# A change to a kernel

A Trainium2 kernel in raw Bass. Each change is traced through the code before it is run; then its result is given, and at the end why.

## The inputs

From the reference program:

~~~python
D_MODEL = 1024
BATCH = 1
SEQ = 512
DEPTH = 2
MEM_LEN = 256
DA_HEADS = 8
DA_HEAD_DIM = 64
DA_V_DIM = 2 * DA_HEAD_DIM
DA_WIDTH = DA_HEADS * DA_V_DIM
QK_WIDTH = DA_HEADS * 2 * DA_HEAD_DIM
LAMBDA_INIT_SCALE = 0.1
CONV_WIDTH = 512
CONV_K = 3
MEM_HEADS = 4
MEM_HEAD_DIM = 128
MEM_WIDTH = MEM_HEADS * MEM_HEAD_DIM
N_BRANCH = 3
ROPE_THETA = 10000.0
Q_BLOCK = 128
N_EXPERTS = 16
N_GROUPS = 4
EXPERTS_PER_GROUP = N_EXPERTS // N_GROUPS
TOP_K = 2
D_FF_EXPERT = 512
EXPERT_BLOCK = 128
LN_EPS = 1e-5
RMS_EPS = 1e-5
DEEPNORM_ALPHA = (2 * DEPTH) ** 0.25
DEEPNORM_BETA = (8 * DEPTH) ** -0.25
IN_SIZES = (QK_WIDTH, QK_WIDTH, DA_WIDTH, CONV_WIDTH, CONV_WIDTH, CONV_WIDTH, MEM_WIDTH, N_BRANCH * D_MODEL)
IN_COLS = sum(IN_SIZES)
IN_SPLITS = tuple(sum(IN_SIZES[:i + 1]) for i in range(len(IN_SIZES) - 1))
DEPTH_2 = 1
RWKV_WIDTH = D_MODEL // 2
RWKV_HEAD = 64
RWKV_HEADS = RWKV_WIDTH // RWKV_HEAD
DECAY_RANK = 64
AAA_RANK = 64
GATE_RANK = 128
LNX_EPS = 64e-5
def setup_inputs(seed=0):
    out = dict(first_inputs(seed))
    for name, value in second_inputs(seed + 1).items():
        if name != "x":
            out[name + "_2"] = value
    return out
def setup_inputs(seed=0):
    import zlib
    import numpy as np
    out = dict(_drawn_inputs(seed))
    spreads = {}
    factors = {'lambda_q1': 5.809,
     'lambda_q2': 4.24,
     'lambda_k2': 4.194,
     'diff_subln_g': 8.0,
     'router_bias': 6.678,
     'b_gate_2': 8.0,
     'rwkv_w2_2': 8.0,
     'rwkv_lnx_b_2': 4.518,
     's5_a_re_2': 200.0,
     's5_b_glu_2': 8.0,
     'ffn_conv_b_2': 3.472,
     's5_a_im_2': 34.576,
     's5_b_re_2': 47.888,
     's5_b_im_2': 47.624,
     's5_c_re_2': 47.864,
     's5_c_im_2': 48.096,
     's5_log_step_2': 37.2}
    for name, (base, spread) in spreads.items():
        noise = np.random.default_rng([zlib.crc32(name.encode()), seed]).standard_normal(out[name].shape)
        drawn = base * np.exp(spread * noise) if base else spread * noise
        out[name] = __import__('jax').numpy.asarray(drawn.astype(out[name].dtype))
    for name, factor in factors.items():
        out[name] = (out[name] * factor).astype(out[name].dtype)
    return out
~~~

## The kernel

This version passes the check below. Parts that the changes do not touch are left out, as marked.

~~~python
from contextlib import ExitStack, nullcontext
import math
import numpy as np
import concourse.bass as bass
from concourse import mybir
F32 = mybir.dt.float32
I32 = mybir.dt.int32
ALU = mybir.AluOpType
ACT = mybir.ActivationFunctionType
AX = mybir.AxisListType.X
P = 128
SEQ = 512
D = 1024
KT = D // P
TT = SEQ // P
DEPTH = 2
HEADS = 8
MEM = 256
MEM_HEADS = 4
CONV = 512
CT = CONV // P
E_N = 16
# ... lines 23 to 36 left out
def constants():
    i = np.arange(P)
    chunk = i // 32
# ... lines 40 to 46 left out
    tables = {
# ... lines 48 to 60 left out
    rows = np.stack([np.broadcast_to(t % 32 != 0, (P, SEQ)), np.broadcast_to(t, (P, SEQ))], 1)
# ... lines 62 to 71 left out
class Columns:
    def __init__(self, widths):
        self.at, n = {}, 0
        for name, w in widths:
            self.at[name] = (n, n + w)
            n += w
        self.total = n
PARAM_WIDTHS = []
for _l in range(DEPTH):
    PARAM_WIDTHS += [(f"subln{_l}", 1), (f"conv_w{_l}", 3 * CT), (f"ln1_g{_l}", KT), (f"ln1_b{_l}", KT),
                     (f"ln2_g{_l}", KT), (f"ln2_b{_l}", KT)]
PARAM_WIDTHS += [("router_bias", E_N), ("norm_mix_pre", KT), ("norm_mix_post", KT), ("norm_ffn_pre", KT),
                 ("norm_ffn_post", KT), ("b_gate", 16), ("shift_mu", 14), ("w0", CT), ("a0", CT), ("k_k", CT),
                 ("k_a", CT), ("r_k", CT), ("lnx_w", CT), ("lnx_b", CT), ("s5_re", 16), ("s5_im", 16),
# ... lines 86 to 91 stand in the diff
def is_split(name):
    return name[0] in SPLIT or name[0] == "in2" and name[2] != 4
# ... lines 94 to 103 left out
    return out
def unfilled(name):
# ... lines 106 to 114 stand in the diff
                names.append(("br_attn", l, half))
            elif (b, half) == (1, 0):
                names.append(("br_conv", l, 0))
# ... lines 118 to 134 left out
def is_overflow(name):
    return name[0] in ("gate", "up", "down") and name[2] >= E_N
S5_STREAM = [("s5_work", 0, 0), ("s5_mats", 0, 0)] + [("s5_tables", 0, _c) for _c in range(4)]
KEPT_UNTIL = {S5_STREAM[0]: ("in2", 0, 5), S5_STREAM[1]: ("in2", 0, 5), ("br_s5", 0, 0): ("sums_out2", 0, 1)}
KEPT_UNTIL |= {("br_mem", _l, 0): ("sums_out", _l, 1) for _l in range(DEPTH)}
SECOND = [("in2", 0, j) for j in (3, 4, 1, 0, 2)] + S5_STREAM + [("glu", 0, 0), ("in2", 0, 5), ("br_rwkv", 0, 0), ("in2", 0, 6),
                                                                 ("in2", 0, 7), ("in2", 0, 8),
                                                                 ("out2", 0, 0), ("out2", 0, 1)]
SECOND += [("ffn_up", 0, _j) for _j in range(FF_T // 2)]
SECOND += [("ffn_down", 0, _j) for _j in range(6)]
# ... lines 145 to 156 left out
def place_stream(names):
    slot, earlier, filled, kept = [], [], [], {}
    last, total, turn = [None] * (RING + 3), [0] * (RING + 3), 0
# ... lines 160 to 175 left out
        last[turn] = i
# ... lines 177 to 180 left out
class Banks:
    def __init__(self, ps, full, free):
        self.ps, self.full, self.free = ps, full, free
        self.uses, self.of, self.turn = [0] * 8, {}, 0
    def plan(self, key, bank=None):
        if bank is None:
            bank, self.turn = self.turn, (self.turn + 1) % 8
        self.of[key] = (bank, self.uses[bank])
        self.uses[bank] += 1
    def bank(self, key):
        return self.ps[self.of[key][0]]
    def vacant(self, key):
        b, n = self.of[key]
        return self.free[b], n
    def full_sem(self, key):
        return self.full[self.of[key][0]]
    def made(self, key):
        b, n = self.of[key]
        return self.full[b], n + 1
    def free_sem(self, key):
        return self.free[self.of[key][0]]
# ... lines 202 to 204 left out
class Tally:
    def __init__(self, sem):
        self.sem, self.base, self.made = sem, 0, 0
    def up(self):
        self.made += 1
        return self.sem
    def at(self, n):
        return self.sem, self.base + n
    def last(self):
        return self.sem, self.made
class Machine:
    def __init__(self, nc, ctx, dram):
        self.nc, self.ctx, self.dram = nc, ctx, dram
        sb, sem = self.sb, self.sem
        self.const = sb("const", [P, len(CONST_NAMES), P])
        self.small = sb("small", [P, 64])
        self.par = sb("par", [P, PARAMS.total])
        self.wr = sb("wr", [P, KT, E_N])
        self.XT = sb("XT", [P, KT, SEQ])
        self.memT = sb("memT", [P, KT, MEM])
        self.rotary = sb("rotary", [P, 2, SEQ])
        self.cos, self.sin = self.rotary[:, 0, :], self.rotary[:, 1, :]
        self.B = [sb(f"B{i}", [P, KT, SEQ]) for i in range(6)]
        self.tmp = sb("tmp", [P, 4, SEQ])
        self.T = [self.tmp[:, i, :] for i in range(4)]
        self.v = sb("vecs", [P, 64])
        self.v2 = sb("chunk_ends", [P, 64])
        self.rt = sb("rt", [P, SEQ])
        self.s5 = sb("s5_columns", [P, 3, 16])
        self.ring = [sb(f"ring{i}", [P, 4096]) for i in range(RING)]
        self.ring += [self.B[i][:, :, :].rearrange("p a b -> p (a b)") for i in (0, 4, 5)]
        ps = [ctx.enter_context(nc.psum_tensor(f"bank{i}", [P, 512], F32)) for i in range(8)]
        self.banks = Banks(ps, [sem(f"bank_full{i}") for i in range(8)], [sem(f"bank_free{i}") for i in range(8)])
        self.ring_full = [sem(f"ring_full{i}") for i in range(RING + 3)]
        self.tallies = {}
        self.table_inputs, self.loaded, self.stored = sem("table_inputs"), sem("loaded"), sem("stored")
        self.x_loaded, self.lambdas_loaded, self.memory_loaded = sem("x_loaded"), sem("lambdas_loaded"), sem("memory_loaded")
        self.load_n = self.store_n = 0
        self.pool_dma, self.pool_n = sem("pool_dma"), 0
        self.matrix_stored = sem("matrix_stored")
        self.tables_stored, self.table_rows, self.restored = [sem("tables_stored0"), sem("tables_stored1")], sem("table_rows"), sem("restored")
        self.stream = stream_names()
        self.index = {n: i for i, n in enumerate(self.stream)}
        self.slot_at, self.earlier, self.filled = place_stream(self.stream)
        self.issued = 0
        self.last_uses = {}
        self.routed = set()
    def sb(self, name, shape, dt=F32):
        return self.ctx.enter_context(self.nc.sbuf_tensor(name, shape, dt))
    def sem(self, name):
        return self.ctx.enter_context(self.nc.semaphore(name))
# ... lines 256 to 260 left out
    def tally(self, name):
        if name not in self.tallies:
            self.tallies[name] = Tally(self.sem(name))
        return self.tallies[name]
    def landed(self, name):
        i = self.index[name]
        return self.ring_full[self.slot_at[i]], self.filled[i]
    def slot_of(self, name):
        return self.ring[self.slot_at[self.index[name]]]
    def slot_vacant(self, name):
        return self.last_uses[self.earlier[self.index[name]]]
    def last_use(self, name, key):
        b, use = self.banks.of[key]
        self.last_uses[self.index[name]] = (self.banks.full[b], use + 1)
    def issue_weights(self, block):
        @block.sync
        def _(sp):
            static = {n: i for i, n in enumerate(static_names())}
            while self.issued < len(self.stream):
# ... lines 280 to 295 left out
                slot, full = self.ring[self.slot_at[i]], self.ring_full[self.slot_at[i]]
# ... lines 297 to 342 left out
            dve.tensor_copy(ang[:, :], pos).then_inc(m.tally("dve_step").up(), 1)
            dve.wait_ge(*m.tally("dve_step").last())
            dve.tensor_scalar(ang[:, :], ang[:, :], m.small[:, INV_FREQ], None, ALU.mult).then_inc(m.tally("dve_step").up(), 1)
# ... lines 346 to 359 left out
            dve.tensor_tensor(half[:, :], half[:, :], half[:, :], ALU.mult).then_inc(m.tally("dve_step").up(), 1)
# ... lines 361 to 363 left out
    dve.tensor_scalar(k[:, :], ang[:, :], 1.0 / (2.0 * math.pi), MAGIC, ALU.mult, ALU.add).then_inc(m.tally("dve_step").up(), 1)
    dve.wait_ge(*m.tally("dve_step").last())
    dve.tensor_scalar(k[:, :], k[:, :], -MAGIC, None, ALU.add).then_inc(m.tally("dve_step").up(), 1)
    dve.wait_ge(*m.tally("dve_step").last())
    for part in (TWO_PI_1, TWO_PI_2, TWO_PI_3):
        dve.scalar_tensor_tensor(ang[:, :], k[:, :], -part, ang[:, :], ALU.mult, ALU.add).then_inc(m.tally("dve_step").up(), 1)
        dve.wait_ge(*m.tally("dve_step").last())
    dve.tensor_scalar(ang[:, :], ang[:, :], 3.1415925, -3.1415925, ALU.min, ALU.max).then_inc(m.tally("dve_step").up(), 1)
    dve.wait_ge(*m.tally("dve_step").last())
def project(m, pe, key, w, col, kts=KT, rhs=None):
    rhs = rhs or (lambda k: m.XT[:, k, :])
    pe.wait_ge(*m.banks.vacant(key))
    bank = m.banks.bank(key)
    for k in range(kts):
        ins = pe.matmul(bank[:, :], w(k, col), rhs(k), start=k == 0, stop=k == kts - 1)
    ins.then_inc(m.banks.full_sem(key), 1)
def by512(slot):
    v = slot[:, :].rearrange("p (k n) -> p k n", k=8)
    return lambda k, c: v[:, k, c * P:(c + 1) * P]
# ... lines 383 to 395 left out
class SevenProducts:
    def __init__(self, m, x, token_sums):
        self.m, self.bk, self.x, self.T = m, m.banks, x, token_sums
        self.names = []
    def chunk(self, name, banks=(0, 1, 2, 3, 4, 5)):
        n = len(self.names)
        self.names.append(name)
        for at, kind in enumerate("xzw"):
            for i in range(2):
                self.bk.plan((kind, *name, i), banks[2 * at + i])
        return n
    def key(self, kind, n, i):
        return (kind, *self.names[n], i)
# ... lines 409 to 414 left out
    def sum_tokens(self, dve):
        made, x, T = self.m.tally("token_sums"), lambda k, n: quarter(self.x, k, n), self.T
        dve.tensor_tensor(T[0], x(0, 1), x(0, 0), ALU.subtract).then_inc(made.up(), 1)
        dve.wait_ge(*made.at(1))
        dve.tensor_tensor(T[1], x(1, 1), T[0], ALU.subtract).then_inc(made.up(), 1)
        dve.tensor_tensor(T[2], x(1, 1), x(0, 1), ALU.subtract).then_inc(made.up(), 1)
        dve.wait_ge(*made.at(2))
        dve.tensor_tensor(T[3], x(1, 0), T[1], ALU.subtract).then_inc(made.up(), 1)
    def sum_weights(self, pool, n):
        m, made, w, s = self.m, self.m.tally("weight_sums"), lambda p, k: self.w(n, p, k), lambda q: self.s(n, q)
# ... lines 425 to 433 left out
    def multiply(self, pe, n, tokens_left=False, pause=None):
        m, bk, T, x = self.m, self.bk, self.T, lambda k, h: quarter(self.x, k, h)
# ... lines 436 to 443 left out
        def first():
# ... lines 445 to 514 left out
    def add_sums(self, dve, n, dest):
        m, bk = self.m, self.bk
        def upper_right():
            for i in range(2):
                dve.wait_ge(*m.tally("p6_kept").at(2 * n + i + 1))
                dve.wait_ge(*bk.made(self.key("z", n, i)))
                dve.tensor_tensor(dest(0, 1, i), self.out("z", n, i), dest(0, 1, i), ALU.add).then_inc(bk.free_sem(self.key("z", n, i)), 1)
        def corner():
            for i in range(2):
                dve.wait_ge(*m.tally("p5_kept").at(2 * n + i + 1))
                dve.wait_ge(*m.tally("p7").at(2 * n + i + 1))
                dve.tensor_tensor(dest(1, 1, i), self.out("x", n, i), dest(1, 1, i), ALU.add).then_inc(m.tally("corner").up(), 1)
        def upper_left():
            for i in range(2):
                dve.wait_ge(*m.tally("p1_kept").at(2 * n + i + 1))
                dve.wait_ge(*bk.made(self.key("w", n, i)))
                dve.tensor_tensor(dest(0, 0, i), self.out("w", n, i), dest(0, 0, i), ALU.add).then_inc(bk.free_sem(self.key("w", n, i)), 1)
        if n == 0:
            upper_left()
            corner()
            upper_right()
        else:
            upper_right()
            corner()
            upper_left()
    def finished(self, eng, n, p, i):
        if p == 0:
            eng.wait_ge(*self.bk.read_done(self.key("z", n, i)))
            eng.wait_ge(*self.bk.read_done(self.key("w", n, i)))
        else:
            eng.wait_ge(*self.m.tally("corner").at(2 * n + i + 1))
            eng.wait_ge(*self.bk.read_done(self.key("x", n, i)))
# ... lines 547 to 550 left out
def qkv(m, l):
    bk = m.banks
    raw = [m.B[3], m.B[4]]
    out = [m.B[0], m.B[1]]
    seven = SevenProducts(m, m.XT, blocks(m.B[5][:, 0:4, :], m.B[5][:, 4:8, :]))
    def dest(n):
# ... lines 557 to 559 left out
    with m.stage() as block:
# ... lines 561 to 588 left out
        def _(dve):
            def turn(n):
# ... lines 591 to 593 left out
                    dve.tensor_tensor(tile(c)[1], tile(c)[0], m.cos[:, :], ALU.mult).then_inc(m.tally("dve_step").up(), 1)
                for c in range(4):
                    dve.wait_ge(*bk.made(("rot", l, n, c)))
                    tmp = m.T[c % 2]
                    dve.tensor_tensor(tmp[:, :], bk.bank(("rot", l, n, c))[:, :], m.sin[:, :], ALU.mult).then_inc(bk.free_sem(("rot", l, n, c)), 1)
                    dve.wait_ge(*bk.read_done(("rot", l, n, c)))
                    dve.wait_ge(*m.tally("dve_step").last())
                    dve.tensor_tensor(tile(c)[1], tile(c)[1], tmp[:, :], ALU.add).then_inc(m.tally("dve_step").up(), 1)
# ... lines 602 to 609 left out
def lam_vectors(m):
    lb = m.B[4][:, 1, :].rearrange("p (n d) -> p n d", d=64)
    dots, exps = m.v[:, 2:6], m.v[:, 50:54]
    with m.stage() as block:
# ... lines 614 to 616 left out
            dve.tensor_tensor(m.T[0][:, 0:256].rearrange("p (n d) -> p n d", d=64), lb[:, 0:8:2, :], lb[:, 1:8:2, :], ALU.mult).then_inc(m.tally("dve_step").up(), 1)
# ... lines 618 to 624 left out
                dve.tensor_tensor(m.v[:, 6:7], exps[:, 2 * l + 1:2 * l + 2], exps[:, 2 * l:2 * l + 1], ALU.subtract).then_inc(m.tally("dve_step").up(), 1)
                dve.wait_ge(*m.tally("dve_step").last())
                dve.tensor_scalar(m.v[:, 47 + 2 * l:48 + 2 * l], m.v[:, 6:7], -lam_init, None, ALU.add).then_inc(m.tally("dve_step").up(), 1)
                dve.wait_ge(*m.tally("dve_step").last())
        @block.scalar
# ... lines 630 to 636 stand in the diff
    prob, mix, mixT = buf
    key = lambda what, *i: (kind + what, l, *i)
    with m.stage() as block:
        for i in range(n_u + 3):
            if i < n_u:
                for c in range(comps):
                    bk.plan(key("score", i, c), (i % 2) * 2 + c)
# ... lines 644 to 650 stand in the diff
                if i < n_u:
                    h, qb = units[i]
                    nk = keys_of(qb)
                    for c in range(comps):
                        pe.wait_ge(*bk.vacant(key("score", i, c)))
# ... lines 656 to 661 stand in the diff
                    pe.wait_ge(*m.tally("mixed_probs").at(u + 1))
                    pe.wait_ge(*bk.vacant(key("T", u)))
# ... lines 664 to 667 left out
                if i >= 3:
# ... lines 669 to 672 left out
                    if qb == 0:
                        pe.wait_ge(*bk.vacant(key("pv", h)))
# ... lines 675 to 678 left out
                    if qb == TT - 1:
                        ins.then_inc(bk.full_sem(key("pv", h)), 1)
# ... lines 681 to 694 left out
        def pv_done(eng, u):
            h, qb = units[u]
            if qb == TT - 1:
                eng.wait_ge(*bk.made(key("pv", h)))
            else:
                eng.wait_ge(*m.tally("partial_output").at(h * (TT - 1) + qb + 1))
        def finish(act, h):
            act.wait_ge(*bk.made(key("pv", h)))
            bank = bk.bank(key("pv", h))
            act.activation(out[:, h, :], bank[:, :], ACT.Copy).then_inc(bk.free_sem(key("pv", h)), 1)
        v = m.v
        @block.vector
        def _(dve):
            def maxima(i):
                nk = keys_of(units[i][1])
                for c in range(comps):
                    dve.wait_ge(*bk.made(key("score", i, c)))
# ... lines 712 to 723 left out
                dve.tensor_scalar(
                    v[:, 12 + (i % 2) * 2:12 + (i % 2) * 2 + comps], v[:, 8 + (i % 2) * 2:8 + (i % 2) * 2 + comps],
                    -scale, None, ALU.mult).then_inc(m.tally("scaled_maxima").up(), 1)
            maxima(0)
            for i in range(n_u):
# ... lines 729 to 736 left out
                dve.reciprocal(v[:, 20 + s:20 + s + comps], v[:, 16 + s:16 + s + comps]).then_inc(m.tally("dve_step").up(), 1)
                dve.wait_ge(*m.tally("dve_step").last())
                if comps == 2:
                    dve.tensor_tensor(v[:, 24:26], v[:, 20 + s:22 + s], v[:, 46 + 2 * l:48 + 2 * l], ALU.mult).then_inc(m.tally("dve_step").up(), 1)
                    dve.wait_ge(*m.tally("dve_step").last())
                    dve.tensor_scalar(m.T[0][:, 0:nk], prob[i % 2][1][:, 0:nk], v[:, 25:26], None, ALU.mult).then_inc(m.tally("dve_step").up(), 1)
# ... lines 743 to 750 left out
        def _(act):
            for i in range(n_u + 2):
                if i < n_u:
# ... lines 754 to 758 left out
                    for c in range(comps):
                        act.wait_ge(*bk.made(key("score", i, c)))
# ... lines 761 to 764 left out
                        ins.then_inc(bk.free_sem(key("score", i, c)), 1)
                    for c in range(comps):
                        act.wait_ge(*bk.read_done(key("score", i, c)))
                    act.activation(v[:, 30:31], v[:, 16 + s:17 + s], ACT.Copy).then_inc(m.tally("probs").up(), 1)
                if i >= 2:
                    u = i - 2
                    h, qb = units[u]
                    nk = keys_of(qb)
                    act.wait_ge(*bk.made(key("T", u)))
                    bank = bk.bank(key("T", u))
                    if u >= 2:
                        pv_done(act, u - 2)
# ... lines 777 to 782 stand in the diff
    q, k, v = m.B[0], m.B[1], m.B[2]
    tmp = m.B[4]
    buf = ([[tmp[:, 2 * i + c, :] for c in range(2)] for i in range(2)], [tmp[:, 4, :], tmp[:, 5, :]],
           [tmp[:, 6, :], tmp[:, 7, :]])
    def score(h, qb, c):
        rows = slice(64 * c, 64 * c + 64)
        return q[rows, h, qb * P:(qb + 1) * P], k[rows, h, 0:(qb + 1) * P]
# ... lines 790 to 803 stand in the diff
        for n in range(4):
# ... lines 805 to 812 stand in the diff
                for j in range(4 * half, 4 * half + 4):
                    pe.wait_ge(*m.tally("squares").at(j + 1))
                    pe.wait_ge(*bk.vacant(("rms", l, j)))
                    bank = bk.bank(("rms", l, j))
# ... lines 817 to 841 stand in the diff
                seven.keep_first(act, n, copy_to(place(n)))
                if n == 0:
                    for j in range(HEADS):
                        act.activation(sq[:, j, :], att[:, j, :], ACT.Square).then_inc(m.tally("squares").up(), 1)
                seven.keep_fifth(act, n, copy_to(place(n)))
                seven.keep_sixth(act, n, copy_to(place(n)))
                if n in (1, 2):
                    for h in range(4 * (n - 1), 4 * n):
# ... lines 850 to 863 stand in the diff
            dve.wait_ge(*m.tally("dve_step").last())
            def variances(half):
                for h in range(4 * half, 4 * half + 4):
                    dve.wait_ge(*bk.made(("rms", l, h)))
                    bank = bk.bank(("rms", l, h))
                    dve.tensor_scalar(sq[:, h, :], bank[:, :], 1.0 / P, RMS_EPS, ALU.mult, ALU.add).then_inc(bk.free_sem(("rms", l, h)), 1)
                    dve.wait_ge(*bk.read_done(("rms", l, h)))
                    dve.tensor_scalar(att[:, h, :], att[:, h, :], m.v[:, 32:33], None, ALU.mult).then_inc(m.tally("mean_squares").up(), 1)
# ... lines 872 to 894 stand in the diff
                dve.wait_ge(*m.tally("dve_step").last())
                dve.tensor_scalar(y, zt, w(2), None, ALU.mult).then_inc(m.tally("dve_step").up(), 1)
                dve.wait_ge(*m.tally("dve_step").last())
                dve.scalar_tensor_tensor(y[:, 1:SEQ], zt[:, 0:SEQ - 1], w(1), y[:, 1:SEQ], ALU.mult, ALU.add).then_inc(m.tally("dve_step").up(), 1)
                dve.wait_ge(*m.tally("dve_step").last())
                dve.scalar_tensor_tensor(y[:, 2:SEQ], zt[:, 0:SEQ - 2], w(0), y[:, 2:SEQ], ALU.mult, ALU.add).then_inc(m.tally("dve_step").up(), 1)
# ... lines 901 to 914 stand in the diff
    softmax_attention(m, l, "mem", MEM_HEADS, 1, lambda qb: MEM,
                      lambda h, qb, c: (m.B[5][:, h, qb * P:(qb + 1) * P], kmT[:, h, :]),
                      lambda h, kb: m.B[5][:, 6 + kb, h * P:(h + 1) * P],
                      m.B[2][:, 4:8, :], P ** -0.5, buf, False)
class S5Tables:
    def __init__(self, m):
        self.m = m
        self.t_row, V = m.rotary[:, 0, :], m.rotary[:, 1, :]
        self.col = [V[:, 16 * i:16 * i + 16] for i in range(15)]
        four = lambda a: a.rearrange("p a b -> p (a b)")
        self.cfull = m.B[4][:, 2:4, :].rearrange("p a (s c) -> p a s c", c=32)
        self.cnew = four(m.B[4][:, 4:7, :])
        self.pair = [four(m.tmp[:, 2:4, :]), four(m.B[4][:, 0:2, :])]
        self.k, self.q = m.T[0], [m.T[1], m.B[4][:, 7, :]]
        self.scratch = m.rt[:, :].rearrange("p (s c) -> p s c", c=32)
# ... lines 930 to 952 left out
    def first_angles(self, act):
# ... lines 954 to 958 left out
        act.activation(sh, t2, ACT.Sin, scale=0.5).then_inc(m.tally("s5_prepared").up(), 1)
# ... lines 960 to 1007 left out
        dve.scalar_tensor_tensor(part[2], part[2], -1.0, self.scratch, ALU.mult, ALU.subtract).then_inc(m.tally("s5_matrix").up(), 1)
# ... lines 1009 to 1029 left out
    def sines(self, act, s):
# ... lines 1031 to 1036 left out
        act.activation(cs, self.q[s % 2], ACT.Sin, scale=math.pi).then_inc(m.tally("act_step").up(), 1)
# ... lines 1038 to 1051 left out
                       13: ((COS, 11), (COS, 12), (TURN, 13)), 17: ((COS, 13), (COS, 14), (TURN, 15)), 20: ((COS, 15),)}
def merge(m, l):
# ... lines 1054 to 1067 stand in the diff
        def _(pe):
            for n in range(6):
                seven.multiply(pe, n)
                for b, j in jobs[4 * n:4 * n + 4]:
# ... lines 1072 to 1077 stand in the diff
                    else:
                        w = (("br_conv", "br_mem")[b - 1], l, 0)
                        pe.wait_ge(*m.landed(w))
                        project(m, pe, ("branch", l, b, j), by1024(m.slot_of(w)), j, CT, rhs[b])
                        if j == KT - 1:
                            m.last_use(w, ("branch", l, b, j))
        @block.scalar
        def _(act):
            for n in range(6):
                if n:
                    act.wait_ge(*bk.read_done(("branch", l, *jobs[4 * n - 1])))
# ... lines 1089 to 1097 left out
                if tables and n == 0:
                    tables.steps(act)
                    tables.first_angles(act)
                if tables:
                    for s in SINES_BESIDE_BRANCH[n]:
                        tables.sines(act, s)
        @block.vector
        def _(dve):
            seven.sum_tokens(dve)
            for n in range(6):
                if tables:
# ... lines 1109 to 1114 stand in the diff
                    i, (b, j) = 4 * n + c, jobs[4 * n + c]
                    if c == 0:
# ... lines 1117 to 1123 stand in the diff
                        dve.tensor_tensor(t, bank[:, :], sig[:, c, :], ALU.mult).then_inc(bk.free_sem(("branch", l, b, j)), 1)
                        dve.wait_ge(*bk.read_done(("branch", l, b, j)))
                        dve.tensor_tensor(merged[:, j, :], merged[:, j, :], t, ALU.add).then_inc(m.tally("dve_step").up(), 1)
                        dve.wait_ge(*m.tally("dve_step").last())
                    if tables and i == 0:
# ... lines 1129 to 1135 left out
        def _(pool):
# ... lines 1137 to 1144 left out
            pool.dma_start(m.dram["s5_scaled_c"], tables.cnew).then_inc(m.matrix_stored, 16)
            for s in range(16):
                pool.wait_ge(*m.tally("s5_cosines").at(s + 1))
                pool.dma_start(m.dram["s5_tables"][s // 4, :, (s % 4) * 1024:(s % 4 + 1) * 1024], tables.pair[s % 2]).then_inc(m.tables_stored[s % 2], 16)
# ... lines 1149 to 1152 left out
def out_projection(m, l):
    seven = SevenProducts(m, m.B[0], blocks(m.B[2][:, 0:4, :], m.B[2][:, 4:8, :]))
    place = lambda n: within(lambda c: m.B[1][:, 4 * n + c, :])
# ... lines 1156 to 1178 left out
def layer_norm(m, l, which):
    bk = m.banks
    t, sq = m.B[1], m.B[4]
# ... lines 1182 to 1231 left out
def route(m, l):
    bk = m.banks
    R = m.B[5]
    at = [0]
# ... lines 1236 to 1244 left out
    logit, score, masked, tmp = area(TT, E_N), area(TT, E_N), area(TT, E_N), area(TT, E_N)
    first, second, both, rank = area(TT, E_N), area(TT, E_N), area(TT, E_N), area(TT, E_N)
# ... lines 1247 to 1292 left out
            dve.tensor_reduce(m1, logit, AX, ALU.max).then_inc(m.tally("dve_step").up(), 1)
# ... lines 1294 to 1296 left out
            dve.tensor_reduce(s1, score, AX, ALU.add).then_inc(m.tally("dve_step").up(), 1)
# ... lines 1298 to 1300 left out
            dve.tensor_tensor(score, score, bc(s1), ALU.mult).then_inc(m.tally("dve_step").up(), 1)
            dve.wait_ge(*m.tally("dve_step").last())
            dve.tensor_reduce(gmax, score.rearrange("p t (g e) -> p t g e", g=G_N), AX, ALU.max).then_inc(m.tally("dve_step").up(), 1)
            dve.wait_ge(*m.tally("dve_step").last())
            dve.tensor_reduce(m1, gmax, AX, ALU.max).then_inc(m.tally("dve_step").up(), 1)
            dve.wait_ge(*m.tally("dve_step").last())
            dve.tensor_tensor(gtmp, gmax, m1.unsqueeze(2).broadcast_to([P, TT, G_N]), ALU.is_equal).then_inc(m.tally("dve_step").up(), 1)
            dve.wait_ge(*m.tally("dve_step").last())
            dve.tensor_tensor(gtmp, gtmp, gkey, ALU.mult).then_inc(m.tally("dve_step").up(), 1)
            dve.wait_ge(*m.tally("dve_step").last())
            dve.tensor_reduce(m1, gtmp, AX, ALU.max).then_inc(m.tally("dve_step").up(), 1)
            dve.wait_ge(*m.tally("dve_step").last())
            dve.tensor_tensor(gsel, gtmp, m1.unsqueeze(2).broadcast_to([P, TT, G_N]), ALU.is_equal).then_inc(m.tally("dve_step").up(), 1)
# ... lines 1314 to 1316 left out
            dve.tensor_tensor(v4(masked), v4(score), g4, ALU.mult).then_inc(m.tally("dve_step").up(), 1)
            dve.wait_ge(*m.tally("dve_step").last())
            dve.tensor_scalar(gtmp, gsel, -1.0, None, ALU.add).then_inc(m.tally("dve_step").up(), 1)
            dve.wait_ge(*m.tally("dve_step").last())
            dve.tensor_tensor(v4(masked), v4(masked), gtmp.unsqueeze(3).broadcast_to([P, TT, G_N, 4]), ALU.add).then_inc(m.tally("dve_step").up(), 1)
            dve.wait_ge(*m.tally("dve_step").last())
            for best, top in ((first, m1), (second, m2)):
                dve.tensor_reduce(top, masked, AX, ALU.max).then_inc(m.tally("dve_step").up(), 1)
                dve.wait_ge(*m.tally("dve_step").last())
                dve.tensor_tensor(tmp, masked, bc(top), ALU.is_equal).then_inc(m.tally("dve_step").up(), 1)
# ... lines 1327 to 1421 left out
def experts(m, l):
# ... lines 1423 to 1435 left out
    with m.stage() as block:
# ... lines 1437 to 1447 left out
        def _(pe):
# ... lines 1449 to 1479 left out
            def gate_and_up(q):
# ... lines 1481 to 1483 left out
                for what, kind in (("g", "gate"), ("u", "up")):
                    pe.wait_ge(*m.landed((kind, l, n)))
                    slot = m.slot_of((kind, l, n))[:, :].rearrange("p (k f) -> p k f", k=8)
# ... lines 1487 to 1496 left out
            def down(q):
                n = order[q]
                pe.wait_ge(*m.landed(("down", l, n)))
                slot = m.slot_of(("down", l, n))[:, :].rearrange("p (k c) -> p k c", k=4)
# ... lines 1501 to 1605 left out
class Alternating:
    def __init__(self, sems):
        self.sems, self.base = sems, [0, 0]
    def of(self, n):
        return self.sems[n % 2]
    def at(self, n):
        return self.sems[n % 2], self.base[n % 2] + 16 * (n // 2 + 1)
# ... lines 1613 to 1714 left out
def mixer(m):
    bk = m.banks
    h = lambda k: m.B[0][:, k, :]
    dest = [m.B[1][:, j, :] for j in range(8)] + [m.B[2][:, j, :] for j in range(6)]
# ... lines 1719 to 1728 left out
    place = lambda n: within(lambda c: u[:, c - 2, :] if n == 0 and c >= 2 else raw_of(n, c))
    keep, norm, rstd = m.v[:, 8:12], m.v[:, 16:48], m.v[:, 48:56]
    head_cols = m.c("head_ones")[:, 0:P:64]
    tok = lambda t: slice(t * P, (t + 1) * P)
    rows = lambda par: slice(64 * par, 64 * par + 64)
    hcol = lambda par, ct: slice(ct * P + 64 * par, ct * P + 64 * par + 64)
    heads = [(par, ct) for ct in range(4) for par in range(2)]
# ... lines 1736 to 1758 left out
    with m.stage() as block:
# ... lines 1760 to 1768 left out
        def plan(*key):
            bk.plan(key, RW_BANKS[turn[0] % len(RW_BANKS)])
            turn[0] += 1
# ... lines 1772 to 2082 left out
        def _(act):
# ... lines 2084 to 2122 left out
            for tg in range(TT + 1):
                if tg < TT:
# ... lines 2125 to 2146 left out
                    for i in range(2):
                        first = (4 * tg + 2 * i) % 8
# ... lines 2149 to 2390 left out
def second_merge(m):
# ... lines 2392 to 2395 left out
    jobs = [(b, j) for b in range(2) for j in range(KT)]
    seven = SevenProducts(m, m.B[0], blocks(m.B[3][:, 0:4, :], m.B[3][:, 4:8, :]))
    place = within(lambda c: sig[:, c, :])
# ... lines 2399 to 2447 left out
def second_out(m):
    seven = SevenProducts(m, m.B[2], blocks(m.B[3][:, 0:4, :], m.B[3][:, 4:8, :]))
    place = lambda n: within(lambda c: m.B[1][:, 4 * n + c, :])
# ... lines 2451 to 2474 left out
def ffn_up(m):
# ... lines 2476 to 2480 left out
    place = lambda j: within(lambda c: z_tiles[4 * (j % 2) + c])
    with m.stage() as block:
# ... lines 2483 to 2511 left out
        def _(dve):
            def convolve(j, i, p):
                col = 2 * j + i + FF_T * p
                w = lambda tap: m.p("ffn_conv_w", tap * 2 * FF_T + col)
                src, dst = z(j, i, p), y(i, p)
                seven.finished(dve, j, p, i)
                dve.tensor_scalar(dst, src, w(2), m.p("ffn_conv_b", col), ALU.mult, ALU.add).then_inc(m.tally("dve_step").up(), 1)
                dve.wait_ge(*m.tally("dve_step").last())
                dve.scalar_tensor_tensor(dst[:, 1:SEQ], src[:, 0:SEQ - 1], w(1), dst[:, 1:SEQ], ALU.mult, ALU.add).then_inc(m.tally("dve_step").up(), 1)
                dve.wait_ge(*m.tally("dve_step").last())
                dve.scalar_tensor_tensor(dst[:, 2:SEQ], src[:, 0:SEQ - 2], w(0), dst[:, 2:SEQ], ALU.mult, ALU.add).then_inc(m.tally("convolved").up(), 1)
# ... lines 2523 to 2541 left out
def ffn_down(m):
    bk = m.banks
    with m.stage() as block:
# ... lines 2545 to 2547 left out
        def _(pe):
            for k in range(FF_T):
                name = ("ffn_down", 0, k // 4)
                pe.wait_ge(*m.landed(name))
                slot = by1024(m.slot_of(name))
# ... lines 2553 to 2721 left out
def kernel(**inputs):
# ... lines 2723 to 2726 left out
    dram = {k[3:]: nc.dram_tensor(k, v.shape, mybir.dt.from_np(v.dtype), kind="ExternalInput").ap()
            for k, v in arrays.items()}
    dram["slots_x"] = nc.dram_tensor("slots_x", (N_BLOCKS * P, D), F32, kind="Internal").ap()
    dram["slots_y"] = nc.dram_tensor("slots_y", (N_BLOCKS * P, D), F32, kind="Internal").ap()
    dram["h_kept"] = nc.dram_tensor("h_kept", (P, KT, SEQ), F32, kind="Internal").ap()
    dram["s5_tables"] = nc.dram_tensor("s5_tables", (4, P, 4096), F32, kind="Internal").ap()
    dram["s5_scaled_c"] = nc.dram_tensor("s5_scaled_c", (P, 1536), F32, kind="Internal").ap()
    dram["x_kept"] = nc.dram_tensor("x_kept", (P, KT, SEQ), F32, kind="Internal").ap()
    dram["out"] = nc.dram_tensor("out_xT", (P, KT, SEQ), F32, kind="ExternalOutput").ap()
# ... lines 2736 to 2739 left out
~~~

## The check

Each version is built for the chip and then run in the instruction-level simulator with its race detector on. The run must end, and the outputs must be finite and agree with the reference within bounds. A version can fail by a data race, a semaphore race, a deadlock, NaN or inf, wrong values, a read of memory that it has not written, or a refusal by the build. The simulator fills memory that was never written with NaN and refuses most reads of bytes that still belong to an earlier tile.

## Change 1, to the kernel above

~~~diff
--- before.py
+++ after.py
@@ -86,6 +86,7 @@
                  ("s5_step", 16), ("s5_d", CT), ("b_glu", CT), ("ffn_conv_w", 3 * 2 * FF_T),
                  ("ffn_conv_b", 2 * FF_T)]
 PARAMS = Columns(PARAM_WIDTHS)
+BRANCHES = (1, 0, 2)
 SPLIT = {"in", "out", "ffn_up", "out2"}
 EARLY_BRANCH = {("in", _l, 14): ("br_mem", _l, 0) for _l in range(DEPTH)}
 EARLY_BRANCH[("in2", 0, 7)] = ("br_s5", 0, 0)
@@ -106,9 +107,9 @@
     return name[0] == "s5_work" or name[0].startswith("sums_")
 def layer_chunks(l):
     names = [("in", l, j) for j in range(6)]
+    names += [("mem_kv", l, 0), ("mem_kv", l, 1)]
     names += [("in", l, j) for j in (6, 7, 8, 9)]
-    names += [("mem_kv", l, 0), ("mem_kv", l, 1)]
-    for b in range(3):
+    for b in BRANCHES:
         for half in range(2):
             names.append(("in", l, 10 + 2 * b + half))
             if b == 0:
@@ -630,7 +631,44 @@
         def _(act):
             act.wait_ge(*m.tally("lambda_dots").at(1))
             act.activation(exps, dots, ACT.Exp).then_inc(m.tally("lambda_exps").up(), 1)
-def softmax_attention(m, l, kind, n_heads, comps, keys_of, score, values, out, scale, buf, mask, clear=False):
+class MemoryKeys:
+    BANK = 7
+    def __init__(self, m, l):
+        self.m, self.l, self.bk = m, l, m.banks
+        self.keys = m.B[5][:, 4:6, :].rearrange("p a (b t) -> p (a b) t", b=2)
+        self.values = [m.B[5][:, 6 + j, :] for j in range(2)]
+    def plan(self):
+        for j in range(6):
+            self.bk.plan(("mk", self.l, j), self.BANK)
+    def multiply(self, pe, i):
+        m, l, bk = self.m, self.l, self.bk
+        j, first = (i // 4, 2 * (i % 4)) if i < 16 else (4 + (i - 16) // 8, (i - 16) % 8)
+        name = ("mem_kv", l, j // 4)
+        if first == 0:
+            pe.wait_ge(m.memory_loaded, 2 * 16)
+            pe.wait_ge(*m.landed(name))
+            pe.wait_ge(*bk.vacant(("mk", l, j)))
+        bank, slot = bk.bank(("mk", l, j)), m.slot_of(name)[:, :].rearrange("p (k n) -> p k n", k=8)
+        if j < 4:
+            for k in (first, first + 1):
+                ins = pe.matmul(bank[:, 0:MEM], slot[:, k, j * P:(j + 1) * P], m.memT[:, k, :], start=k == 0, stop=k == KT - 1)
+        else:
+            k, rows = first, slice((j - 4) * P, (j - 3) * P)
+            ins = pe.matmul(bank[:, :], m.memT[:, k, rows], slot[:, k, :], start=k == 0, stop=k == KT - 1)
+        if k == KT - 1:
+            ins.then_inc(bk.full_sem(("mk", l, j)), 1)
+            if j in (3, 5):
+                m.last_use(name, ("mk", l, j))
+    def keep(self, act, i):
+        if i % 4 != 3 or i >= 16 and i % 8 != 7:
+            return
+        j = i // 4 if i < 16 else 4 + (i - 16) // 8
+        key = ("mk", self.l, j)
+        act.wait_ge(*self.bk.made(key))
+        bank = self.bk.bank(key)
+        dest, made = (self.keys[:, j, :], bank[:, 0:MEM]) if j < 4 else (self.values[j - 4], bank[:, :])
+        act.activation(dest, made, ACT.Copy).then_inc(self.bk.free_sem(key), 1)
+def softmax_attention(m, l, kind, n_heads, comps, keys_of, score, values, out, scale, buf, mask, clear=False, beside=None):
     bk = m.banks
     units = [(h, qb) for h in range(n_heads) for qb in range(TT)]
     n_u = len(units)
@@ -644,7 +682,9 @@
             if 2 <= i < n_u + 2:
                 bk.plan(key("T", i - 2), 4 + i % 2)
             if i >= 3 and units[i - 3][1] == 0:
-                bk.plan(key("pv", units[i - 3][0]), 6 + units[i - 3][0] % 2)
+                bk.plan(key("pv", units[i - 3][0]), 6 if beside else 6 + units[i - 3][0] % 2)
+        if beside:
+            beside.plan()
         @block.tensor
         def _(pe):
             for i in range(n_u + 3):
@@ -656,6 +696,8 @@
                         bank = bk.bank(key("score", i, c))
                         q, k = score(h, qb, c)
                         pe.matmul(bank[:, 0:nk], q, k, start=True, stop=True).then_inc(bk.full_sem(key("score", i, c)), 1)
+                    if beside:
+                        beside.multiply(pe, i)
                 if 2 <= i < n_u + 2:
                     u = i - 2
                     nk = keys_of(units[u][1])
@@ -777,6 +819,8 @@
                     act.activation(mixT[u % 2][:, 0:nk], bank[:, 0:nk], ACT.Copy).then_inc(bk.free_sem(key("T", u)), 1)
                     if u >= 1 and units[u - 1][1] == TT - 1:
                         finish(act, units[u - 1][0])
+                if beside and i < n_u:
+                    beside.keep(act, i)
             finish(act, n_heads - 1)
         m.issue_weights(block)
 def attention(m, l):
@@ -790,14 +834,18 @@
     def values(h, kb):
         return v[:, 2 * kb + h // 4, (h % 4) * P:(h % 4 + 1) * P]
     softmax_attention(m, l, "att", HEADS, 2, lambda qb: (qb + 1) * P, score, values, m.B[3], 64 ** -0.5, buf, True,
-                      clear=l == 0)
+                      clear=l == 0, beside=MemoryKeys(m, l))
+def scale_head(m, dve, h):
+    att, root = m.B[3][:, h, :], m.B[4][:, h, :]
+    dve.reciprocal(root, root).then_inc(m.tally("dve_step").up(), 1)
+    dve.wait_ge(*m.tally("dve_step").last())
+    dve.tensor_tensor(att, att, root, ALU.mult).then_inc(m.tally("scaled_heads").up(), 1)
 def conv_and_memory_inputs(m, l):
     bk = m.banks
     att, sq = m.B[3], m.B[4]
     lam_init = 0.8 - 0.6 * math.exp(-0.3 * l)
     cb, cc, cu, z = m.B[0], m.B[0], m.B[1], m.B[1]
     dest = [m.B[0][:, j, :] for j in range(8)] + [m.B[1][:, j, :] for j in range(4)] + [m.B[5][:, j, :] for j in range(4)]
-    kmT = m.B[5][:, 4:6, :].rearrange("p a (b t) -> p (a b) t", b=2)
     seven = SevenProducts(m, m.XT, blocks(m.B[2][:, 4:8, :], m.tmp[:, :, :]))
     place = lambda n: within(lambda c: dest[4 * n + c])
     with m.stage() as block:
@@ -805,8 +853,6 @@
             seven.chunk(("in", l, 6 + n))
         for j in range(HEADS):
             bk.plan(("rms", l, j), 6 + j % 2)
-        for j in range(6):
-            bk.plan(("mk", l, j), (6, 7, 2, 3, 4, 5)[j])
         @block.tensor
         def _(pe):
             def mean_squares(half):
@@ -817,25 +863,6 @@
                     pe.matmul(bank[:, :], m.c("ones"), sq[:, j, :], start=True, stop=True).then_inc(bk.full_sem(("rms", l, j)), 1)
             for n in range(4):
                 seven.multiply(pe, n, pause=(lambda: mean_squares(n - 1)) if n in (1, 2) else None)
-            pe.wait_ge(m.memory_loaded, 2 * 16)
-            pe.wait_ge(*m.landed(("mem_kv", l, 0)))
-            slot = by512(m.slot_of(("mem_kv", l, 0)))
-            for j in range(4):
-                pe.wait_ge(*bk.vacant(("mk", l, j)))
-                bank = bk.bank(("mk", l, j))
-                for k in range(KT):
-                    ins = pe.matmul(bank[:, 0:MEM], slot(k, j), m.memT[:, k, :], start=k == 0, stop=k == KT - 1)
-                ins.then_inc(bk.full_sem(("mk", l, j)), 1)
-            m.last_use(("mem_kv", l, 0), ("mk", l, 3))
-            pe.wait_ge(*m.landed(("mem_kv", l, 1)))
-            slot = m.slot_of(("mem_kv", l, 1))[:, :].rearrange("p (k n) -> p k n", k=8)
-            for j in range(2):
-                pe.wait_ge(*bk.vacant(("mk", l, 4 + j)))
-                bank = bk.bank(("mk", l, 4 + j))
-                for k in range(KT):
-                    ins = pe.matmul(bank[:, :], m.memT[:, k, j * P:(j + 1) * P], slot[:, k, :], start=k == 0, stop=k == KT - 1)
-                ins.then_inc(bk.full_sem(("mk", l, 4 + j)), 1)
-            m.last_use(("mem_kv", l, 1), ("mk", l, 5))
         @block.scalar
         def _(act):
             for n in range(4):
@@ -850,14 +877,6 @@
                         act.wait_ge(*m.tally("mean_squares").at(h + 1))
                         act.activation(sq[:, h, :], sq[:, h, :], ACT.Sqrt).then_inc(m.tally("roots").up(), 1)
                 seven.last_quarter(act, n, copy_to(place(n)))
-            for j in range(4):
-                act.wait_ge(*bk.made(("mk", l, j)))
-                bank = bk.bank(("mk", l, j))
-                act.activation(kmT[:, j, :], bank[:, 0:MEM], ACT.Copy).then_inc(bk.free_sem(("mk", l, j)), 1)
-            for j in range(2):
-                act.wait_ge(*bk.made(("mk", l, 4 + j)))
-                bank = bk.bank(("mk", l, 4 + j))
-                act.activation(m.B[5][:, 6 + j, :], bank[:, :], ACT.Copy).then_inc(bk.free_sem(("mk", l, 4 + j)), 1)
         @block.vector
         def _(dve):
             dve.tensor_scalar(m.v[:, 32:33], m.p(f"subln{l}"), 1.0 - lam_init, None, ALU.mult).then_inc(m.tally("dve_step").up(), 1)
@@ -872,23 +891,8 @@
             def scaled(heads):
                 for h in heads:
                     dve.wait_ge(*m.tally("roots").at(h + 1))
-                    dve.reciprocal(sq[:, h, :], sq[:, h, :]).then_inc(m.tally("dve_step").up(), 1)
-                    dve.wait_ge(*m.tally("dve_step").last())
-                    dve.tensor_tensor(att[:, h, :], att[:, h, :], sq[:, h, :], ALU.mult).then_inc(m.tally("dve_step").up(), 1)
-                    dve.wait_ge(*m.tally("dve_step").last())
-            seven.sum_tokens(dve)
-            for n in range(4):
-                if n in (1, 2):
-                    variances(n - 1)
-                if n == 3:
-                    scaled(range(4))
-                seven.add_sums(dve, n, place(n))
-            for n in (1, 2):
-                for i in range(2):
-                    seven.finished(dve, n, 0, i)
-                    seven.finished(dve, n, 1, i)
-            seven.finished(dve, 0, 1, 1)
-            for j in range(CT):
+                    scale_head(m, dve, h)
+            def convolve(j):
                 w = lambda tap: m.p(f"conv_w{l}", tap * CT + j)
                 zt, y = m.B[1][:, 4 + j, :], m.B[2][:, j, :]
                 dve.tensor_tensor(zt, m.B[0][:, 4 + j, :], m.B[1][:, j, :], ALU.mult).then_inc(m.tally("dve_step").up(), 1)
@@ -901,14 +905,30 @@
                 dve.wait_ge(*m.tally("dve_step").last())
                 dve.tensor_tensor(y, y, m.B[0][:, j, :], ALU.mult).then_inc(m.tally("dve_step").up(), 1)
                 dve.wait_ge(*m.tally("dve_step").last())
-                scaled(range(4 + j, 5 + j))
+            seven.sum_tokens(dve)
+            for n in range(4):
+                if n in (1, 2):
+                    variances(n - 1)
+                if n == 2:
+                    scaled(range(3))
+                if n == 3:
+                    for done in (1, 2):
+                        for i in range(2):
+                            seven.finished(dve, done, 0, i)
+                            seven.finished(dve, done, 1, i)
+                    seven.finished(dve, 0, 1, 1)
+                    for j in range(3):
+                        convolve(j)
+                seven.add_sums(dve, n, place(n))
+            convolve(3)
+            scaled((3,))
         @block.gpsimd
         def _(pool):
             for n in range(4):
                 seven.sum_weights(pool, n)
         m.issue_weights(block)
 def memory_attention(m, l):
-    tmp = m.B[4]
+    tmp = m.B[0]
     kmT = m.B[5][:, 4:6, :].rearrange("p a (b t) -> p (a b) t", b=2)
     buf = ([[tmp[:, 2 * i + c, :] for c in range(2)] for i in range(2)], [tmp[:, 4, :], tmp[:, 5, :]],
            [tmp[:, 6, :], tmp[:, 7, :]])
@@ -1054,14 +1074,14 @@
     bk = m.banks
     merged, sig = m.B[0], m.B[1]
     rhs = [lambda k: m.B[3][:, k, :], lambda k: m.B[2][:, k, :], lambda k: m.B[2][:, 4 + k, :]]
-    jobs = [(b, j) for b in range(3) for j in range(KT)]
+    jobs = [(b, j) for b in BRANCHES for j in range(KT)]
     m.rho, m.f_short, m.f_small = (m.s5[:, i, :] for i in range(3))
     tables = S5Tables(m) if l == DEPTH - 1 else None
     seven = SevenProducts(m, m.XT, blocks(m.B[5][:, 0:4, :], m.B[5][:, 4:8, :]))
     place = within(lambda c: sig[:, c, :])
     with m.stage() as block:
         for n in range(6):
-            seven.chunk(("in", l, 10 + n))
+            seven.chunk(("in", l, 10 + 2 * BRANCHES[n // 2] + n % 2))
             for b, j in jobs[4 * n:4 * n + 4]:
                 bk.plan(("branch", l, b, j), 6 + j % 2)
         @block.tensor
@@ -1072,6 +1092,7 @@
                     if b == 0:
                         w = ("br_attn", l, j // 4)
                         pe.wait_ge(*m.landed(w))
+                        pe.wait_ge(*m.tally("scaled_heads").at(4))
                         project(m, pe, ("branch", l, b, j), by512(m.slot_of(w)), j % 4, KT, rhs[0])
                         if j % 4 == 3:
                             m.last_use(w, ("branch", l, b, j))
@@ -1109,6 +1130,9 @@
                     for step, s in STEPS_BESIDE_GATE[n]:
                         step(tables, dve, s)
                 seven.add_sums(dve, n, place)
+                if n < 2:
+                    for h in (4 + 2 * n, 5 + 2 * n):
+                        scale_head(m, dve, h)
                 if tables and n < 5:
                     seven.sum_weights(dve, n + 1)
                 for c in range(4):
@@ -1117,7 +1141,7 @@
                         dve.wait_ge(*m.tally("gates").at(4 * n + 4))
                     dve.wait_ge(*bk.made(("branch", l, b, j)))
                     bank = bk.bank(("branch", l, b, j))
-                    if b == 0:
+                    if b == BRANCHES[0]:
                         dve.tensor_tensor(merged[:, j, :], bank[:, :], sig[:, c, :], ALU.mult).then_inc(bk.free_sem(("branch", l, b, j)), 1)
                     else:
                         t = sig[:, 4 + c, :]
~~~

### Trace

1. Hunks in order.
 - `BRANCHES = (1, 0, 2)` sets the branch order. `layer_chunks` moves `mem_kv` ahead of chunks 6 to 9 and orders the gate chunks by `BRANCHES`.
 - `MemoryKeys` makes the memory keys and values in bank 7, destination `m.B[5][:, 4:8, :]`, beside the attention units.
 - `softmax_attention` gains `beside`; with it, `pv` stays in bank 6.
 - `scale_head` does a reciprocal in `m.B[4][:, h, :]`, then multiplies into `m.B[3][:, h, :]`, with tally `scaled_heads`.
 - The conv stage drops the `mk` work, scales only heads 0 to 3, and convolves tiles 0 to 2 before the last `add_sums`.
 - `memory_attention` takes `m.B[0]` as scratch instead of `m.B[4]`.
 - `merge` reorders chunks and jobs, scales heads 4 to 7 in trips 0 and 1, and PE waits `scaled_heads` at 4.

2. `MemoryKeys` indices, with 32 units. i=0 gives j=0, k=0,1; i=3 gives k=6,7 and the increment; i=15 gives j=3, k=6,7; i=16 gives j=4, k=0; i=23 gives k=7; i=24 to 31 is j=5. `keep` acts at i=3, 7, 11, 15, 23, 31; at 19 and 27 the test `i % 8 != 7` returns. Each `made` has its increment at k=7, so production and evacuation match, six each.

3. Banks in that stage: scores 0 to 3, T 4 and 5, `pv` 6, `mk` 7. Could the single `pv` bank lock? PE at i=4h+3 waits for `finish(h-1)`, which ACT does at its iteration 4h+2. That needs T(4h) and `pv(h-1)`, both issued by PE at 4h+2. At i=4 PE waits for `mk` 0 to be read, which ACT does at the end of iteration 3 after T(1), made by PE at i=3. No cycle appears.

4. `mem_kv` must land by the attention stage. Its new place after chunks 0 to 5 puts it ahead of chunks 6 to 9, and `m.last_use` is recorded at j=3 and j=5. The issue of `memory_loaded` is in lines left out; nothing printed places it later than attention.

5. Conv stage: does `convolve(0..2)` at n=3 read finished tiles? It follows `finished` for chunks 1 and 2, both p and i, and for (0, 1, 1). Chunk 2's z and w `read_done` counts lie on the same bank semaphores as those of chunks 0 and 1, so they include the earlier increments. It writes `m.B[1][:, 4:7]` and `m.B[2][:, 0:3]`; the weight sums are in `m.B[2][:, 4:8]` and `m.tmp`. The spaces are disjoint. `convolve(3)` comes after `add_sums(3)`.

6. Heads 0 to 2 at n=2 wait `roots` at 1 to 3, which ACT raises in its trip 1, before anything needing DVE trip 2. Head 3 closes the stage. Roots 4 to 7 are made by ACT in trip 2 and stay in `m.B[4][:, 4:8, :]` across the memory stage, whose scratch is now `m.B[0]`. `m.B[0]` held conv inputs, all consumed.

7. Merge counts: `scale_head` runs for heads 4, 5 at n=0 and 6, 7 at n=1, four increments. The stage-relative `at(4)` agrees, if `base` is renewed per stage as `p1_kept` at `2 * n + i + 1` requires. Branch 0 jobs begin at n=2, so PE's wait is met. The order of gate chunks, 12, 13, 10, 11, 14, 15, matches the jobs and the stream. `b == BRANCHES[0]` initialises `merged`.

8. Who else writes `m.B[4]` in merge? In layer 0 `tables` is None, so nobody. In layer 1, `S5Tables` lays out `self.cnew = four(m.B[4][:, 4:7, :])`, `self.pair` second half in `m.B[4][:, 0:2, :]`, `self.cfull` in `m.B[4][:, 2:4, :]` and `self.q` second in `m.B[4][:, 7, :]`. Roots 4, 5, 6 are exactly `cnew`, 1536 columns; root 7 is exactly `q[1]`. Formerly every root was spent before merge; now they live there while the tables are built. No table buffer moved in the diff.

9. Timing of the tables. Pool issues the `s5_scaled_c` store from `tables.cnew` before its loop over `s5_cosines`, so `cnew` must be filled before any table store. COS uses two `pair` buffers, so COS 2 needs store 0 finished. The schedule shows `13: ((COS, 11), (COS, 12), (TURN, 13))`, so by job 13 twelve tables are already through. The matrix therefore falls early, near jobs 0 to 4; the exact lines are left out. ACT starts `steps` and `first_angles` at n=0, and SINES for each s follow per trip; TURN 1 writes `q[1]` early for the same reason.

10. Is head 6's in-place reciprocal at n=1 ordered with the `cnew` store? The printed waits ahead of it are those of `add_sums`, on bank and kept tallies from PE and ACT. The store signals `matrix_stored`, which no printed DVE line waits on. The Trainium skill's page on DMA says only the completion semaphore tells that a DMA is finished. With `cnew` filled by then, DVE writes `m.B[4][:, 6, :]` while the store may still read it. The stored matrix could then be altered.

11. The same overlap spoils data as well: the matrix write replaces root 6 and TURN 1 replaces root 7 before they are inverted, so heads 6 and 7 would be scaled by table contents. For `q[1]`, if SINES 1 ran in ACT trip 0, the ACT order and the kept waits of trip 1 cover the access; if it ran in trip 1, the DVE write is unordered with ACT's read too.

12. Weighing. The memory keys, bank use, convolution order and counts close. The shared bytes of `m.B[4]` in layer 1 do not: an unordered store from `cnew` against `scale_head` is met during the run, ahead of the value comparison, which would also suffer. The placement of the matrix step is unseen, so a purely numerical failure remains possible. The forecast is a data race on `m.B[4]` in the last layer's merge.

Verdict before the run: it fails with a data race (chance of passing: 14 in 100).

### Result

The version failed with a data race.

~~~text
RaceCondition: Single-core race (core 0)
WRITE(B4) without proper synchronization with prior op READ(B4) that updates matrix_stored to 16, but this WRITE only waited on matrix_stored >= 0. The prior op is SDMA packets on SWDGE queue 0 (qPoolDynamic) engines 0,1,2,3,4,5,6,7,8,9,10,11,12,13,14,15 (#80 on engine 0).
Prior Instruction I-13815 :  PL DMACopy wait:S[s5_matrix]>=1 out=[dt.float32@s5_scaled_c_set:[[1536, 128], [1, 1536]]] in=[dt.float32@B4_set+2048:[[4096, 128], [1, 1536]]] queue=qPoolDynamic mode=Copy oob_is_err=True cce_op=AluOpType.bypass single_packet=False ant_dge_precooked=False  update:S[matrix_stored]+=16
Current Instruction I-13379 : DVE Reciprocal out=[dt.float32@B4_set+3072:[[4096, 128], [1, 512]]] in=[dt.float32@B4_set+3072:[[4096, 128], [1, 512]]]  update:S[dve_step]++1
~~~

## Trying a fix

Step 10 found it: I-13815 stores `cnew` from `B4_set+2048`, 1536 columns, raising `matrix_stored`; I-13379 is head 6's reciprocal at 6 * 512 = 3072, waiting only for 0. Roots 4 to 7 must be spent before any table step, which step 11 also needs.

~~~diff
--- before.py
+++ after.py
@@ -1126,4 +1126,8 @@
         def _(dve):
             seven.sum_tokens(dve)
+            if tables:
+                for h in range(4, 8):
+                    scale_head(m, dve, h)
+                dve.wait_ge(*m.tally("scaled_heads").last())
             for n in range(6):
                 if tables:
@@ -1131,5 +1135,5 @@
                         step(tables, dve, s)
                 seven.add_sums(dve, n, place)
-                if n < 2:
+                if n < 2 and not tables:
                     for h in (4 + 2 * n, 5 + 2 * n):
                         scale_head(m, dve, h)
~~~

In layer 1 the vector queue now inverts and applies roots 4 to 7 before its first table step, and its wait puts both `cnew` and `q[1]` writes after those accesses. `scaled_heads` still rises by four per merge, so the `at(4)` wait of PE holds. Layer 0 keeps its order. No buffer or new wait cycle is added. The risks are an unprinted writer of these tiles outside the vector queue, and a later fault that the race hid. Chance of passing: 83 in 100.

The patched version deadlocked.

~~~text
DeadlockException: Deadlock detected!
simulate(): machine quiescent with 25 timeline(s) still parked — deadlock:
  Core 0: PE waits for ACT, ACT waits for DVE, DVE waits for PE.
  The program has branches, so an instruction said to be still to come may never run.
  Core 0: PE is stuck at I-12443 (Matmult, kernel.py:379): bank_free6 (Sem114) is 84 and must be >= 85. ACT I-14376 (Activation, kernel.py:1313) would add 1, but comes 158 instructions after I-12992, where ACT is stuck; 51 more instructions would add to it.
  Core 0: ACT is stuck at I-12992 (EventSema
~~~

### A second try, on top of the first

The first race is gone; a deadlock that it likely hid now shows. PE stands in `project` with `bank_free6` at 84, needing 85. In the last layer's merge DVE frees that bank after a branch product, but first runs `sum_weights(dve, n + 1)`. That call likely waits on a ring slot through a left-out line. With `BRANCHES = (1, 0, 2)`, `br_conv` is used in trips 0 and 1 and released only by job 7. If the sums of trip 2 reuse its slot, DVE waits in trip 1, before its jobs, for a product whose PE queue waits on DVE for banks 6 and 7; ACT then waits on DVE. The sums of chunk n must follow all jobs of trip n - 1, so they belong at the head of trip n.

~~~diff
--- before.py
+++ after.py
@@ -1131,4 +1131,6 @@
                 dve.wait_ge(*m.tally("scaled_heads").last())
             for n in range(6):
+                if tables and n:
+                    seven.sum_weights(dve, n)
                 if tables:
                     for step, s in STEPS_BESIDE_GATE[n]:
@@ -1138,6 +1140,4 @@
                     for h in (4 + 2 * n, 5 + 2 * n):
                         scale_head(m, dve, h)
-                if tables and n < 5:
-                    seven.sum_weights(dve, n + 1)
                 for c in range(4):
                     i, (b, j) = 4 * n + c, jobs[4 * n + c]
~~~

PE issues all products of trip n - 1 before `multiply(pe, n)`, and DVE now frees them all before it may wait for a slot that they release. The sums keep their order and count, five calls for chunks 1 to 5. A new cycle would need a table step inside a job to wait for sines of the next trip; the printed keys 13, 17 and 20 do not suggest one. The left-out slot placement remains the main doubt. Chance of passing: 73 in 100.

The patched version passed the check.

The race is gone, and moving `sum_weights` ends the deadlock; the slot reuse given for it is a guess at left-out lines, and the patched version was not run on a chip. "must follow all jobs of trip n - 1" is too strong: a chunk's sums must follow only the jobs on which what they wait for depends. Holding back all five sums orders more than that. "Roots 4 to 7 must be spent before any table step" is too strong as well: each root must be spent only before the first table write to its tile.

## Why change 1 failed

The race rule: bytes that a DMA reads may be written by a compute engine only once that engine is ordered after the DMA's read, for example by the DMA's completion semaphore, or the write must come before the DMA can start. The Trainium skill's DMA page gives only that semaphore as proof of completion. Before the change the conv stage spent every root, so the tables had these tiles to themselves.

The second fault has another rule: an in-order queue must not wait, ahead of an instruction, for work that itself depends on that instruction. The last run bears out the place of the weight sums, since moving that call alone ended the deadlock. Which ring slot closed the circle rests on the left-out placement. Before the change `br_attn` was taken in two halves, each released within one trip, while `br_conv` came later; putting `br_conv` first likely moved its long hold under sums that wait for its slot.

A chip could be harmed by the race: the store can pick up inverted entries; apart from the race, head 6 is likely scaled by matrix data, since root 6 was overwritten first. The circular wait would hang it.

The trace in hindsight. Steps 8 and 10 decided the first run. Step 7 checked the chunk order against jobs and stream, but not how long `br_conv` now holds its slot while DVE makes the next sums; no step looked for a cycle in `merge`, and the second run met one. Step 5 is false in "the weight sums are in `m.B[2][:, 4:8]` and `m.tmp`": that third argument is `token_sums`, kept as `self.T`. Step 9 is false in "twelve tables are already through": `COS` 11 and 12 stand at entry 13 itself, so tables 0 to 10, eleven, precede it. Step 10 is false in "The printed waits ahead of it are those of `add_sums`": the jobs of trip 0 also wait on `gates` and on the branch banks, though none of these waits is for the store. Steps 4, 9 and 11 lean on left-out lines; the message settles that the matrix comes early. Of step 11's second fault, the patched version spends roots 4 to 7 before every table step; the place of `TURN` 1 is not printed, and head 7's failure was not seen in a run.

To carry over. When a change defers the use of data into a later stage, list every alias of that buffer in that stage, DMA sources included, and check that the deferred use of the data comes before the alias's first write, and that each write to bytes that a DMA reads comes before that DMA can start or is ordered after its read, for example by its completion semaphore. When it also reorders a stream, check for each in-order queue that nothing it waits for depends on what it has yet to issue.
